# A change to a kernel

A Trainium2 kernel in Tile. Each change is traced through the code before it is run; then its result is given, and at the end why.

## The inputs

From the reference program:

~~~python
D_MODEL = 1024
BATCH = 1
SEQ = 512
DEPTH = 2
MLA_HEADS = 8
MLA_NOPE = 64
MLA_ROPE = 32
MLA_V = 64
MLA_Q_RANK = 256
MLA_KV_RANK = 128
ROPE_BASE = 10000.0
Q_BLOCK = 128
POS_MAX_OFFSET = 4096
MLSTM_HEADS = 4
MLSTM_DH = 64
MLSTM_CHUNK = 64
M_INIT = -1e30
SSD_HEADS = 4
SSD_HEADDIM = 64
SSD_GROUPS = 2
SSD_HPG = SSD_HEADS // SSD_GROUPS
SSD_STATE = 128
SSD_CONV = 5
SSD_CHUNK = 128
MLA_OUT = MLA_HEADS * MLA_V
MLSTM_W = MLSTM_HEADS * MLSTM_DH
SSD_INNER = SSD_HEADS * SSD_HEADDIM
MIX_WIDTH = MLA_OUT + MLSTM_W + SSD_INNER
SSD_CONV_DIM = SSD_INNER + 2 * SSD_GROUPS * SSD_STATE
IN_SIZES = (MLA_Q_RANK, MLA_KV_RANK, MLA_ROPE,
            MLSTM_W, MLSTM_W, MLSTM_W, MLSTM_W, 4 * MLSTM_HEADS,
            SSD_INNER, SSD_CONV_DIM, 2 * SSD_HEADS)
IN_WIDTH = sum(IN_SIZES)
N_GROUPS = 4
EXPERTS_PER_GROUP = 4
N_EXPERTS = N_GROUPS * EXPERTS_PER_GROUP
TOP_K = 2
D_EXPERT = 256
DEEPNORM_ALPHA = (2 * DEPTH) ** 0.25
DEEPNORM_BETA = (8 * DEPTH) ** -0.25
def setup_inputs(seed=0):
    out = dict(first_inputs(seed))
    for name, value in second_inputs(seed + 1).items():
        if name != "x":
            out[name + "_2"] = value
    return out
def setup_inputs(seed=0):
    import zlib
    import numpy as np
    out = dict(_drawn_inputs(seed))
    spreads = {}
    factors = {'mla_q_norm': 8.0,
     'mla_kv_norm': 8.0,
     'mlstm_norm': 6.533,
     'ssd_conv_b': 3.964,
     'ssd_d': 8.0,
     'ssd_norm': 4.462,
     'router_group_b': 5.733,
     'router_expert_b': 7.81}
    for name, (base, spread) in spreads.items():
        noise = np.random.default_rng([zlib.crc32(name.encode()), seed]).standard_normal(out[name].shape)
        drawn = base * np.exp(spread * noise) if base else spread * noise
        out[name] = __import__('jax').numpy.asarray(drawn.astype(out[name].dtype))
    for name, factor in factors.items():
        out[name] = (out[name] * factor).astype(out[name].dtype)
    return out
~~~

## The kernel

This version passes the check below. Parts that the changes do not touch are left out, as marked.

~~~python
import math
from contextlib import ExitStack
import numpy as np
import concourse.bass as bass
import concourse.tile as tile
from concourse import mybir
from concourse._compat import with_exitstack
from concourse.masks import make_identity
F32 = mybir.dt.float32
F16 = mybir.dt.float16
BF16 = mybir.dt.bfloat16
I32 = mybir.dt.int32
AF = mybir.ActivationFunctionType
ALU = mybir.AluOpType
AX = mybir.AxisListType
PSUM = bass.MemoryType.PSUM
DRAM = bass.MemoryType.DRAM
P = 128
T = 512
NT = 4
# ... lines 21 to 26 left out
NEXP = 16
# ... lines 28 to 35 left out
class Kern:
    EW = 6
    def __init__(self, ctx, tc, ap, out, tap=None):
        self.ctx, self.tc, self.nc, self.ap, self.out = ctx, tc, tc.nc, ap, out
        self.tap = tap or (lambda *a: None)
        p = lambda name, bufs, **k: ctx.enter_context(self.pool(name, bufs, **k))
        self.cst = p("cst", 1)
        self.wst = p("wst", 2)
        self.wsp = p("wsp", 4)
        self.xtp = p("xtp", 1)
        self.sm = p("sm", 2)
        self.ps = p("ps", 1, space=PSUM)
# ... lines 48 to 50 left out
    def pool(self, name, bufs=1, **k):
        return self.tc.tile_pool(name=name, bufs=bufs, reuse_waits="tile", **k)
    def acc(self, name="acc", tag=None):
        self.turn = not getattr(self, "turn", False)
# ... lines 55 to 60 stand in the diff
        nc, c = self.nc, self.cst
        self.idf = c.tile([P, P], F32, name="idf")
        make_identity(nc, self.idf)
# ... lines 64 to 81 left out
        nc.vector.tensor_copy(self.sel, sel.unsqueeze(2).to_broadcast([8, 8, P]))
    def wload(self, src, n, scale, pool=None, stage=None):
        nc = self.nc
        wsp = pool or self.wsp
        wst = self.wst
# ... lines 87 to 89 left out
        st = wst.tile([P, 2048], F32, tag="wst", name="wst", bufs=2)
        nc.sync.dma_start(st[:, :n], src)
        wh = wsp.tile([P, 2048], F16, tag="wh", name="wh")
        wl = wsp.tile([P, 2048], F16, tag="wl", name="wl")
        for a in range(0, n, 1024):
            b = min(n, a + 1024)
            nc.scalar.activation(wh[:, a:b], st[:, a:b], AF.Copy, scale=scale)
            nc.vector.scalar_tensor_tensor(wl[:, a:b], st[:, a:b], scale, wh[:, a:b],
                                           op0=ALU.mult, op1=ALU.subtract)
        return wh, wl
    def split(self, hi, lo, src, scale=1.0):
        nc = self.nc
        nc.scalar.activation(hi, src, AF.Copy, scale=scale)
        nc.vector.scalar_tensor_tensor(lo, src, scale, hi, op0=ALU.mult, op1=ALU.subtract)
# ... lines 104 to 108 left out
    def rsqrt(self, name, a, n):
        nc = self.nc
        y = self.sm.tile([P, 32], F32, tag="rs_y", name=name)[:, :n]
        q = self.sm.tile([P, 32], F32, tag="rs_q", name=name + "q")[:, :n]
        nc.vector.tensor_scalar(y.bitcast(I32), a.bitcast(I32), -0.5, float(0x5F3759DF),
                                op0=ALU.mult, op1=ALU.add)
        if n == 1:
            h = self.sm.tile([P, 1], F32, tag="rs_h", name=name + "h")
            nc.vector.tensor_scalar(h, a, -0.5, None, op0=ALU.mult)
        for _ in range(3):
            if n == 1:
                nc.vector.scalar_tensor_tensor(q, y, h, y, op0=ALU.mult, op1=ALU.mult)
            else:
                nc.vector.scalar_tensor_tensor(q, y, -0.5, y, op0=ALU.mult, op1=ALU.mult)
                nc.vector.tensor_tensor(q, q, a, op=ALU.mult)
            nc.vector.scalar_tensor_tensor(y, q, 1.5, y, op0=ALU.add, op1=ALU.mult)
        return y
    def xT_tiles(self, pool, tag):
        return [pool.tile([P, KD, T], F16, tag=tag + i, name=tag + i) for i in "hl"]
    def xT_tile(self, src, t, dst, scale):
        nc = self.nc
        ts = slice(t * P, (t + 1) * P)
        for g in range(2):
            ps = self.pso("xT")
# ... lines 133 to 137 left out
    def layernorm(self, x, src, u, g, b):
        nc = self.nc
        st = self.sm.tile([P, 2, 6], F32, name="ln_st")
        mv = self.sm.tile([P, 2], F32, name="ln_mv")
        for h in range(2):
            nc.vector.bn_stats(st[:, h, :], src[h])
        nc.vector.bn_aggr(mv, st.rearrange("p a b -> p (a b)"))
        a = self.sm.tile([P, 1], F32, name="ln_a")
        nc.vector.tensor_scalar(a, mv[:, 1:2], u * u, 1e-5, op0=ALU.mult, op1=ALU.add)
        for h in range(2):
            hs = slice(h * 512, (h + 1) * 512)
            nc.vector.scalar_tensor_tensor(x[:, hs], src[h], mv[:, 0:1], g[:, hs], op0=ALU.subtract, op1=ALU.mult)
        rs = self.rsqrt("ln_rs", a, 1)
        nc.vector.scalar_tensor_tensor(x, x, rs, b, op0=ALU.mult, op1=ALU.add)
# ... lines 152 to 160 left out
    def rms_x(self, pool, x, g):
# ... lines 162 to 164 left out
        nc.scalar.activation(xn, x, AF.Square, accum_out=a)
        nc.vector.tensor_scalar(a, a, 1.0 / D, 1e-6, op0=ALU.mult, op1=ALU.add)
        rs = self.rsqrt("xn_rs", a, 1)
        nc.vector.scalar_tensor_tensor(xn, x, rs, g, op0=ALU.mult, op1=ALU.mult)
# ... lines 169 to 182 left out
    def finish(self, nx, pool, t, x, g=None, scale=1.0):
# ... lines 184 to 192 left out
        if kind == "moe":
            xr = pool.tile([P, 2, D], F16, tag="xrow", name="xrow", bufs=2)
            nc.scalar.activation(xr[:, 0, :], x, AF.Copy)
            nc.gpsimd.tensor_tensor(xr[:, 1, :], x, xr[:, 0, :], op=ALU.subtract)
            nc.scalar.dma_start(nx["rows"][t * P:(t + 1) * P, :], xr.rearrange("p a d -> p (a d)"))
            xa = pool.tile([P, D], F32, tag="xa", name="xa", bufs=2)
# ... lines 199 to 206 left out
    def mix_part(self, pool, k, src):
        ps = self.pso("mixT")
        for t in range(NT):
            self.nc.tensor.transpose(ps[:, t * P:(t + 1) * P], src[:, t, :], self.idf)
        self.split(self.mT[0][:, k, :], self.mT[1][:, k, :], ps, AS)
    def proj_out(self, l, key, cur, nx, ln=None):
        nc, tc = self.nc, self.tc
        with self.pool("po", 1) as po:
# ... lines 215 to 220 left out
            for t in range(NT):
                x = po.tile([P, D], F32, tag="px", name="px", bufs=2)
                if ln is not None:
                    ps = [self.tm_gemm(m[0], m[1], ch[h], 512, t, "gO", res=(cur["xT"], h))
                          for h in range(2)]
                    self.layernorm(x, ps, u, lg, lb)
                else:
                    nc.scalar.dma_start(x, cur["res"][t * P:(t + 1) * P])
                    for h in range(2):
                        ps = self.tm_gemm(m[0], m[1], ch[h], 512, t, "gO")
# ... lines 231 to 236 left out
    def rope1_tables(self):
        nc, c = self.nc, self.c1
# ... lines 239 to 244 left out
        with self.pool("rp", 1) as rp:
# ... lines 246 to 254 left out
            nc.vector.tensor_scalar(nn, nn, magic, None, op0=ALU.subtract)
            c1 = 6.28125
            c2 = float(np.float32(int((2 * math.pi - c1) * 2 ** 21) / 2 ** 21))
            c3 = 2 * math.pi - c1 - c2
            for cc in (c1, c2, c3):
# ... lines 260 to 268 left out
            ps = self.pso("tabk")
# ... lines 270 to 272 left out
    def params1(self, l):
        nc, c = self.nc, self.p1
        pr = {}
        for name, n in (("gq", 2), ("gkv", 1), ("cw", 6 * 6)):
            pr[name] = c.tile([P, n], F32, name=name)
            nc.gpsimd.dma_start(pr[name], self.ap["p1_" + name][l])
        for name, n in (("gb", 24), ("alog", 8), ("mng", 256), ("sng", 256), ("sd", 4)):
            pr[name] = c.tile([P, n], F32, name=name)
            self.bcast_row(pr[name], self.ap["p1_" + name][l], n)
        return pr
    def tm_gemm(self, xh, xl, chunks, n, t, name, tag=None, res=None):
        ps = self.acc(name, tag)
        parts = [(wh, wl, k) for wh, wl, ks in chunks for k in range(ks)]
        for i, (wh, wl, k) in enumerate(parts):
            self.mm3(ps[:, :n], xh[:, i, t * P:(t + 1) * P], xl[:, i, t * P:(t + 1) * P],
                     wh[:, k * n:(k + 1) * n], wl[:, k * n:(k + 1) * n], i == 0, i == len(parts) - 1)
            if i == 0 and res is not None:
                (rh, rl), h = res
                for j in range(4):
                    c = slice(j * P, (j + 1) * P)
# ... lines 293 to 300 stand in the diff
                kk = k0 + k
                self.mm3(ps[:m, :], wh[:, k * n + c0:k * n + c0 + m], wl[:, k * n + c0:k * n + c0 + m],
                         xh[:, kk, :], xl[:, kk, :], kk == 0, kk == last)
            k0 += ks
        return ps
    def block1(self, l, cur):
        with ExitStack() as es:
            with self.pool("p1") as self.p1:
                with self.pool("p2", 2, side="right") as self.p2, self.pool("dr", 1, space=DRAM) as self.dr:
# ... lines 310 to 314 left out
    def mixer1(self, l, cur):
        p1 = self.p1
        pr = self.params1(l)
        xh, xl = cur["xT"]
# ... lines 319 to 324 left out
        cA = load("wA", None, 472)
        with r("la") as la:
            with r("qa") as self.qa:
                with r("gp") as self.gp:
                    pa = self.qa.tile([P, NT, 472], F32, name="pa")
# ... lines 330 to 336 stand in the diff
                        self.nc.scalar.activation(junk[:, :128], pa[:, t, 256:384], AF.Square,
                                                  accum_out=ss[:, 1, t:t + 1])
                    cD = load("wB", 2, 512)
                    cC = load("wB", 1, 512)
                    self.gates1(l, pr, pa)
                lat = self.mla_latents(la, pr, pa, ss)
            with r("qm") as qm, r("m1") as m1:
                with r("s1") as self.q1, r("s2") as s2:
                    sd = self.ssd_tiles()
# ... lines 346 to 358 stand in the diff
    def gates1(self, l, pr, pa):
        nc, p1 = self.nc, self.p1
        gr = self.gp.tile([P, NT, 24], F32, name="gr")
        nc.vector.tensor_tensor(gr, pa[:, :, 448:472], pr["gb"].unsqueeze(1).to_broadcast([P, NT, 24]),
# ... lines 363 to 367 left out
        z = self.gp.tile([P, NT, 16], F32, name="gz")
# ... lines 369 to 381 left out
        nc.scalar.activation(pr["alog"], pr["alog"], AF.Exp)
# ... lines 383 to 387 left out
        for j, g in ((1, 2), (3, 3)):
            nc.vector.scalar_tensor_tensor(
                mt[:, :, 32 * j:32 * j + 4], sp[:, :, 4 * g:4 * g + 4], -1.0,
                pr["alog"][:, 4 * (g - 2):4 * (g - 2) + 4].unsqueeze(1).to_broadcast([P, NT, 4]),
# ... lines 392 to 399 left out
        for nm, src in (("rowL", mt), ("rowI", mi)):
            ps = self.pso(nm)
# ... lines 402 to 406 left out
        L, I = rows
        cs_ = self.gp.tile([P, T], F32, name="cs")
        if not hasattr(self, "segf"):
            self.segf = self.c1.tile([P, T], F32, name="segf")
# ... lines 411 to 418 left out
        nc.vector.tensor_tensor(ub, I, cs_, op=ALU.subtract)
# ... lines 420 to 428 left out
        fr, br = slice(0, 32), slice(64, 96)
        cme = self.sm.tile([P, NT], F32, name="cme")
        dc = self.sm.tile([P, NT], F32, name="dc")
# ... lines 432 to 435 left out
        nc.vector.tensor_tensor(dc[fr, 1:4], cme[fr, 0:3], cme[fr, 1:4], op=ALU.subtract)
        nc.vector.tensor_tensor(dc[br, 0:3], cme[br, 1:4], cme[br, 0:3], op=ALU.subtract)
        for q, e_ in ((32, 127), (96, 0)):
            r = slice(q, q + 32)
            tot = c3[r, :, e_:e_ + 1]
            nc.vector.tensor_copy(dc[r], tot[:, :, 0])
            nc.vector.tensor_tensor(u3[r], tot.to_broadcast([32, NT, P]), c3[r], op=ALU.subtract)
# ... lines 443 to 452 left out
        nc.vector.tensor_tensor(w3[fr, 1:4], n3[fr, 1:4], cme[fr, 0:3].unsqueeze(2).to_broadcast([32, 3, P]),
                                op=ALU.add)
        nc.vector.tensor_tensor(w3[br, 0:3], n3[br, 0:3], cme[br, 1:4].unsqueeze(2).to_broadcast([32, 3, P]),
# ... lines 456 to 460 left out
        nc.vector.tensor_tensor(we.rearrange("p (c i) -> p c i", c=NT), u3,
                                cme.unsqueeze(2).to_broadcast([P, NT, P]), op=ALU.subtract)
# ... lines 463 to 465 left out
        nc.vector.tensor_tensor(
            dd, self.idf.rearrange("p (q r) -> p q r", q=4)[:, :, :4].unsqueeze(3).to_broadcast([P, 4, 4, NT]),
            dc.unsqueeze(1).unsqueeze(1).to_broadcast([P, 4, 4, NT]), op=ALU.mult)
        ones = self.gp.tile([P, P], F32, name="ones")
        nc.gpsimd.memset(ones, 1.0)
        ps = self.pso("decb")
# ... lines 472 to 474 left out
        self.ubc = p1.tile([P, NT, P], F32, name="ubc")
        self.wec = p1.tile([P, NT, 4, 4], F32, name="wec")
# ... lines 477 to 483 stand in the diff
                nc.scalar.activation(self.ubc, ps.rearrange("p (t f) -> p t f", t=NT), AF.Copy)
            elif i == 1:
# ... lines 486 to 488 left out
    def mla_latents(self, la, pr, pa, ss):
        nc, p1 = self.nc, self.qa
# ... lines 491 to 493 left out
        rs = self.rsqrt("mla_rs", a.rearrange("p a b -> p (a b)"), 8)
# ... lines 495 to 502 left out
        for t in range(NT):
            nc.scalar.activation(pa[:, t, 0:256], pa[:, t, 0:256], AF.Copy, scale=rs[:, t:t + 1])
            nc.scalar.activation(pa[:, t, 256:384], pa[:, t, 256:384], AF.Copy, scale=rs[:, 4 + t:5 + t])
        cq = [la.tile([P, 2, T], F16, name="cq%d" % i) for i in range(2)]
        ckv = [la.tile([P, 1, T], F16, name="ckv%d" % i) for i in range(2)]
        krh = [la.tile([P, T], F16, name="krh%d" % i) for i in range(2)]
        gs = p1.tile([P, 3], F32, name="gs")
# ... lines 510 to 516 stand in the diff
            if j < 2:
                self.split(cq[0][:, j], cq[1][:, j], ps, gs[:, j:j + 1])
            elif j == 2:
# ... lines 520 to 523 left out
    def mla(self, p1, l, lat):
        nc, p2 = self.nc, self.p2
# ... lines 526 to 529 left out
        for t in range(NT):
            ps = self.acc("gV")
# ... lines 532 to 537 left out
        def project(g):
            mx = p2.tile([P, NT, HG], F32, name="mx")
            for i, h in enumerate(range(g * HG, (g + 1) * HG)):
# ... lines 541 to 547 stand in the diff
                    nc.gpsimd.tensor_copy(K[h][j][64:128], krh[j][64:128])
                if h % 2 == 0:
                    kps = self.fm_gemm(ckv[0], ckv[1], wkv, 1024, h * 64, P, "gK")
                self.split(K[h][0][0:64], K[h][1][0:64], kps[64 * (h % 2):64 * (h % 2) + 64],
                           1.0 / WS_UKV)
                for t in range(NT):
                    ps = self.acc("sM")
                    nc.tensor.matmul(ps, Q[h][0][:, t * P:(t + 1) * P], K[h][0], start=True, stop=True)
                    nc.vector.tensor_reduce(mx[:, t, i:i + 1], ps, axis=AX.X, op=ALU.max)
            return self.max_rows(mx, HG)
        mrow = project(0)
        for g in range(8 // HG):
            nrow = project(g + 1) if (g + 1) * HG < 8 else None
            for i, h in enumerate(range(g * HG, (g + 1) * HG)):
                pt = self.softmax_T(
                    lambda s, ps, st: [
                        self.mm3(ps, K[h][0][:, s * P:(s + 1) * P], K[h][1][:, s * P:(s + 1) * P],
                                 Q[h][0], Q[h][1], True, False),
                        nc.tensor.matmul(ps, self.sel[:HG, i, :], mrow[:HG], start=False, stop=True)],
                    scale, [0] * NT, v[0] is None)
                o = self.pso("o")
# ... lines 569 to 575 stand in the diff
            mrow = nrow
    def max_rows(self, mx, n):
        nc = self.nc
        nc.vector.tensor_scalar(mx, mx, -1.0 / 256, None, op0=ALU.mult)
        ps = self.pso("mxT")
        for t in range(NT):
            nc.tensor.transpose(ps[:n, t * P:(t + 1) * P], mx[:, t, :], self.idf)
        mrow = self.p2.tile([8, T], F16, tag="mrow", name="mrow")
        nc.scalar.activation(mrow[:n], ps[:n], AF.Copy)
        return mrow
    def ptile(self, name="pt"):
        return self.ptp.tile([P, T], F32, tag=name, name=name, bufs=self.npt[name != "pt"])
    def softmax_T(self, scores, scale, starts, halves):
        nc, out = self.nc, []
        for s in range(NT):
# ... lines 591 to 593 left out
            e = self.ptile("pe" if halves else "pt")
            nc.scalar.activation(e[:, c:], ps[:, c:], AF.Exp, scale=scale / (AS * AS))
            if halves:
                hl = self.ptile().bitcast(F16).rearrange("p (a t) -> p a t", a=2)
                nc.scalar.activation(hl[:, 0, c:], e[:, c:], AF.Copy)
                nc.vector.tensor_tensor(hl[:, 1, c:], e[:, c:], hl[:, 0, c:], op=ALU.subtract)
# ... lines 600 to 622 left out
    def pv(self, out, terms):
        mm = self.nc.tensor.matmul
        for i, (p, b, v) in enumerate(terms):
            bs, first, last = slice(b * P, (b + 1) * P), i == 0, i == len(terms) - 1
# ... lines 627 to 632 left out
    def norm_out(self, o, stride, dv, dst):
        nc = self.nc
        o3 = o[:, :NT * stride].rearrange("p (t d) -> p t d", t=NT)
        r = self.sm.tile([P, NT, 1], F32, tag="rcp", name="rcp")
        nc.vector.reciprocal(r, o3[:, :, dv:dv + 1])
        nc.vector.tensor_tensor(dst, o3[:, :, :dv], r.to_broadcast([P, NT, dv]), op=ALU.mult)
    def ssd_tiles(self):
        p1 = self.q1
        return {"bc": p1.tile([P, 4, T], F32, name="bc"), "bt": p1.tile([P, 2, NT, P], F32, name="bt"),
                "xs": p1.tile([P, NT, 256], F32, name="xs"),
                "sz": p1.tile([P, NT, 256], F32, name="sz")}
    def ssd_conv(self, b, pr, xh, xl, cC, cD, sd, u):
# ... lines 645 to 653 stand in the diff
        nc.scalar.activation(xp[:, 2:T + 2], ps, AF.Copy, scale=u)
        y = p1.tile([P, T], F32, tag="cvy", name="cvy", bufs=1)
        nc.scalar.activation(y, xp[:, 0:T], AF.Identity, scale=cw[:, b, 0:1], bias=cw[:, b, 5:6])
# ... lines 657 to 668 stand in the diff
            if b < 2:
                nc.scalar.activation(sd["xs"][:, :, b * P:(b + 1) * P], p3, AF.Copy, scale=0.5)
            else:
                nc.scalar.activation(sd["bt"][:, b - 2], p3, AF.Copy)
# ... lines 673 to 679 stand in the diff
                    self.mm3(ps[:, :256], xh[:, kk, t * P:(t + 1) * P], xl[:, kk, t * P:(t + 1) * P],
                             wh[:, k * 512:k * 512 + 256], wl[:, k * 512:k * 512 + 256], kk == 0, kk == 7)
            th = p2.tile([P, 256], F32, tag="zth", name="zth")
            nc.scalar.activation(th, ps[:, :256], AF.Tanh, scale=0.5 * u)
            nc.vector.scalar_tensor_tensor(sz[:, t, :], th, 1.0, ps[:, :256], op0=ALU.add, op1=ALU.mult)
    def decays(self, pool, rows, h, q):
        nc = self.nc
        e = pool.tile([P, 2, NT, P], F32, tag="dk", name="dk", bufs=2)
        nc.sync.dma_start(e.rearrange("p d c i -> p (d c i)"),
                          rows[h:h + 1].rearrange("h d t -> h (d t)").partition_broadcast(P))
        for d_, m in enumerate((self.m_lt, self.m_gt)):
            nc.gpsimd.tensor_tensor(e[:, d_], e[:, d_], m.unsqueeze(1).to_broadcast([P, NT, P]), op=ALU.add)
# ... lines 692 to 695 left out
    def blocks(self, lhs, rhs):
        ps = self.pss("diag")
        for t in range(NT):
            ts = slice(t * P, (t + 1) * P)
# ... lines 700 to 703 left out
    def ssd_core(self, s2, m1, g, pr, sd, u):
        nc, p1, p2, dt = self.nc, self.q1, self.p2, self.dt
        bc, bt, xs, sz = (sd[k] for k in ("bc", "bt", "xs", "sz"))
        gc = slice(g * P, (g + 1) * P)
        B, C = bc[:, g], bc[:, 2 + g]
        xg = xs[:, :, gc].rearrange("p t (e d) -> p t e d", e=2)
        wd = s2.tile([P, NT, 2, 2], F32, name="wd")
        xw = s2.tile([P, NT, 2, P], F32, tag="xw", name="xw")
        for d_ in range(2):
            nc.vector.tensor_tensor(wd[:, :, d_], self.wec[:, :, 2 * d_ + 1, 2 * g:2 * g + 2],
                                    dt[:, :, 4 * d_ + 2 * g:4 * d_ + 2 * g + 2], op=ALU.mult)
            t3 = slice(d_, d_ + 3)
            nc.vector.tensor_tensor(xw[:, t3, d_].rearrange("p t (e d) -> p t e d", e=2), xg[:, t3],
# ... lines 717 to 723 stand in the diff
                nc.tensor.matmul(ps[:, c:c + n], bt[:, g, t], xw[:, t, a:b].rearrange("p d n -> p (d n)"),
                                 start=True, stop=True)
                for d_ in range(a, b):
                    U[t, d_] = ps[:, c:c + P]
                    c += P
        st = s2.tile([P, NT, 2, P], F32, name="sst")
        for d_ in range(2):
            ts = (1, 2, 3) if d_ == 0 else (2, 1, 0)
            step = 1 if d_ == 0 else -1
            nc.scalar.activation(st[:, ts[0], d_], U[ts[0] - step, d_], AF.Copy)
            for t in ts[1:]:
                for e in range(2):
                    ec = slice(64 * e, 64 * e + 64)
                    nc.vector.scalar_tensor_tensor(
# ... lines 738 to 743 stand in the diff
            h = 2 * g + e
            dk = self.decays(m1, self.d_nc[1], h, 1)
            w = dk[:, 0]
            nc.vector.tensor_tensor(w, w, dt[:, :, h:h + 1].to_broadcast([P, NT, P]), op=ALU.mult)
# ... lines 748 to 750 left out
            pe = s2.tile([P, T], F32, tag="spe", name="spe", bufs=2)
# ... lines 752 to 756 left out
        for e in range(2):
            h = 2 * g + e
            xv = xs[:, :, h * 64:(h + 1) * 64]
# ... lines 760 to 769 stand in the diff
                nc.tensor.matmul(ps[:, c:c + n], C[:, t * P:(t + 1) * P],
                                 st[:, t, a:b].rearrange("p d n -> p (d n)"), start=True, stop=True)
                r = self.flo[:, t, 2 * a + 1:2 * b:2, 2 * g:2 * g + 2]
                nc.vector.tensor_tensor(ti[:, t, a:b].rearrange("p d (e n) -> p d e n", e=2),
                                        ps[:, c:c + n].rearrange("p (d e n) -> p d e n", d=b - a, e=2),
                                        r.unsqueeze(3).to_broadcast([P, b - a, 2, 64]), op=ALU.mult)
# ... lines 776 to 779 left out
        a = self.sm.tile([P, NT], F32, tag="ssda", name="ssda")
        for t in range(NT):
            sq = p2.tile([P, P], F32, tag="dg", name="ssq")
            nc.scalar.activation(sq, yg[:, t], AF.Square, accum_out=a[:, t:t + 1])
        nc.vector.tensor_scalar(a, a, 1.0 / 128, 1e-6, op0=ALU.mult, op1=ALU.add)
        rs = self.rsqrt("ssd_rs", a, NT)
# ... lines 786 to 817 stand in the diff
            self.qs = p1.tile([P, 2, T], F32, tag="mqs", name="mqs", bufs=2)
            for j in range(2):
                nc.sync.dma_start(self.qs[64 * j:64 * j + 64].rearrange("p d t -> p (d t)"),
                                  self.d_wi[h + j:h + j + 1].rearrange("h d t -> h (d t)").partition_broadcast(64))
            for d_ in range(2):
                ts = slice(P * (1 - d_), P * (4 - d_))
                nc.vector.tensor_tensor(self.qs[:, d_, ts], self.qs[:, d_, ts], q[i][:, ts], op=ALU.mult)
            self.mst = p1.tile([P, NT, 2, 66], F32, tag="mst", name="mst", bufs=2)
        vw = p1.tile([P, NT, 2, 66], F32, tag="vw", name="vw", bufs=1)
        for d_ in range(2):
# ... lines 828 to 834 stand in the diff
            nc.tensor.matmul(ps[:, c:c + n], kt[:, i, t], vw[:, t, a:b].rearrange("p d n -> p (d n)"),
                             start=True, stop=True)
            for d_ in range(a, b):
                U[t, d_] = ps[r, c:c + 66]
                c += 66
        for d_ in range(2):
            ts = (1, 2, 3) if d_ == 0 else (2, 1, 0)
            step = 1 if d_ == 0 else -1
            nc.scalar.activation(self.mst[r, ts[0], d_], U[ts[0] - step, d_], AF.Copy)
            for t in ts[1:]:
                nc.vector.scalar_tensor_tensor(self.mst[r, t, d_], self.mst[r, t - step, d_],
                                               self.dec[r, 2 * d_, h, t - step:t - step + 1], U[t - step, d_],
                                               op0=ALU.mult, op1=ALU.add)
        dk = self.decays(p1, self.d_nc[0], h, 0)
        ps = self.blocks(k[i][r], q[i][r])
        for d_ in range(2):
            e = dk[:, d_].rearrange("p c i -> p (c i)")
            nc.vector.tensor_tensor(e, ps, e, op=ALU.mult)
            o = self.pso("lo")
            for t in range(NT):
                inter = self.DST[t][0] <= d_ < self.DST[t][1]
                c = slice(t * 66, t * 66 + 65)
# ... lines 857 to 861 left out
            den = self.sm.tile([P, NT, 1], F32, tag="den", name="den")
            nc.vector.tensor_scalar(den, o3[:, :, 64:65], -1.0, None, op0=ALU.mult)
            nc.vector.tensor_tensor(den, den, o3[:, :, 64:65], op=ALU.max)
# ... lines 865 to 895 stand in the diff
        nc.vector.tensor_scalar(self.tri, self.m_gt, 0.0, None, op0=ALU.is_lt)
        self.ones_h = c.tile([P, P], F16, name="ones_h")
# ... lines 898 to 907 left out
    def first_max(self, mp, v, name):
# ... lines 909 to 912 left out
        rev = self.rev4.unsqueeze(1).to_broadcast([P, NT, 4])
        nc.vector.tensor_reduce(m, v, axis=AX.X, op=ALU.max)
        nc.vector.tensor_tensor(oh, v, m.to_broadcast([P, NT, 4]), op=ALU.is_equal)
        nc.vector.tensor_tensor(oh, oh, rev, op=ALU.mult)
        nc.vector.tensor_reduce(k, oh, axis=AX.X, op=ALU.max)
        nc.vector.tensor_tensor(oh, oh, k.to_broadcast([P, NT, 4]), op=ALU.is_equal)
        return oh, m
    def moe(self, l, cur):
        nc, tc = self.nc, self.tc
        with ExitStack() as es:
            mp = es.enter_context(self.pool("mp", 1))
            m2 = es.enter_context(self.pool("m2", 2))
            xh, xl = cur["xT"]
# ... lines 926 to 933 left out
            ps = self.pso("rlog")
            for t in range(NT):
                for k in range(KD):
                    self.mm3(ps[:, 20 * t:20 * t + 20], xh[:, k, t * P:(t + 1) * P], xl[:, k, t * P:(t + 1) * P],
                             wrh[:, k], wrl[:, k], k == 0, k == KD - 1)
            lg = mp.tile([P, NT, 20], F32, name="lg")
            nc.vector.scalar_tensor_tensor(lg, ps[:, :80].rearrange("p (t e) -> p t e", t=NT),
                                           1.0 / (AS * WS_IN), rb.unsqueeze(1).to_broadcast([P, NT, 20]),
# ... lines 942 to 944 left out
            nc.vector.tensor_tensor(ge, lg[:, :, 0:4], gm.to_broadcast([P, NT, 4]), op=ALU.subtract)
            nc.scalar.activation(ge, ge, AF.Exp)
            gp = mp.tile([P, NT, 1], F32, name="gp")
            nc.vector.tensor_reduce(gp, ge, axis=AX.X, op=ALU.add)
            nc.vector.reciprocal(gp, gp)
            sel = mp.tile([P, NT, 4], F32, name="esel")
            tmp = mp.tile([P, NT, 4], F32, name="etmp")
            for g in range(4):
                dst = sel if g == 0 else tmp
                nc.vector.tensor_tensor(dst, lg[:, :, 4 + 4 * g:8 + 4 * g],
                                        oh[:, :, g:g + 1].to_broadcast([P, NT, 4]), op=ALU.mult)
                if g:
                    nc.vector.tensor_tensor(sel, sel, tmp, op=ALU.add)
            o1, e1 = self.first_max(mp, sel, "e1")
            s2 = mp.tile([P, NT, 4], F32, name="s2")
            nc.vector.scalar_tensor_tensor(s2, o1, NEG, sel, op0=ALU.mult, op1=ALU.add)
            o2, e2 = self.first_max(mp, s2, "e2")
            w2 = mp.tile([P, NT, 1], F32, name="w2")
            w1 = mp.tile([P, NT, 1], F32, name="w1")
            nc.vector.tensor_tensor(w2, e2, e1, op=ALU.subtract)
# ... lines 965 to 969 left out
            nc.vector.tensor_tensor(s2, o1, o2, op=ALU.add)
            nc.vector.tensor_tensor(o1, o1, w1.to_broadcast([P, NT, 4]), op=ALU.mult)
            nc.vector.tensor_tensor(o2, o2, w2.to_broadcast([P, NT, 4]), op=ALU.mult)
# ... lines 973 to 976 left out
            for g in range(4):
                og = oh[:, :, g:g + 1].to_broadcast([P, NT, 4])
                nc.vector.tensor_tensor(msk[:, :, 4 * g:4 * g + 4], s2, og, op=ALU.mult)
                nc.vector.tensor_tensor(cmb[:, :, 4 * g:4 * g + 4], o1, og, op=ALU.mult)
            nc.vector.tensor_copy(mskh, msk)
            ps = self.pso("pos")
# ... lines 983 to 1017 left out
            chunks = [(e, i) for e in range(NEXP) for i in range(3)]
# ... lines 1019 to 1050 left out
            def front(e):
# ... lines 1052 to 1056 left out
                for i in range(2):
                    pt = self.pso("xgT", F16, 1024)
# ... lines 1059 to 1092 left out
        ps = self.acc("gu", "acc")
# ... lines 1094 to 1099 left out
    def expert_out(self, m2, ps, dn, c, put):
        nc = self.nc
        us = 1.0 / (AS * WS_IN)
        th = m2.tile([P, 256], F32, tag="eth", name="eth")
# ... lines 1104 to 1106 left out
        pt = self.pss("hT")
# ... lines 1108 to 1151 left out
    def mix2(self, l, cur):
        nc, b1 = self.nc, self.b1
        xh, xl = cur["xT"]
# ... lines 1155 to 1197 left out
        def dput(h, ot):
            i, m = divmod(h, 2)
            for half, o in enumerate(ot):
# ... lines 1201 to 1203 left out
                if m == 0 and half == 0:
                    self.mo = b1.tile([P, NT, P], F32, tag="mo", name="mo")
# ... lines 1206 to 1213 left out
            if m == 1:
                d = self.mo
                a = self.sm.tile([P, NT], F32, tag="dss", name="dss")
                sq = self.p2.tile([P, P], F32, tag="dsq", name="dsq", bufs=1)
# ... lines 1218 to 1220 left out
                rs = self.rsqrt("d_rs", a, NT)
# ... lines 1222 to 1234 left out
    def put_head(self, k, h, o):
        if h % 2 == 0:
            self.mo = self.b1.tile([P, NT, P], F32, tag="mo", name="mo")
# ... lines 1238 to 1240 left out
    def diff_lambda(self, l):
# ... lines 1242 to 1245 left out
        pr = b1.tile([P, 2, 64], F32, name="lpp")
# ... lines 1247 to 1250 left out
        nc.vector.tensor_reduce(s, pr, axis=AX.X, op=ALU.add)
# ... lines 1252 to 1269 left out
    def heads_T(self, src, tag, name, bufs):
        nc = self.nc
        o = self.p2.tile([P, 2, T], F16, tag=tag, name=name, bufs=bufs)
        pt = self.pso(name + "p", F16, 1024)
# ... lines 1274 to 1278 left out
    def qk_heads(self, xh, xl, ch, tab, norm, all_q, u):
        nc, p2 = self.nc, self.p2
        ra = p2.tile([P, 2, NT, 4, 64], F32, tag="ra", name="ra", bufs=2)
        st = p2.tile([P, 2, NT, 4, 128], F16, tag="qst", name="qst", bufs=1)
        ss = self.sm.tile([P, 2, NT, 4], F32, tag="qkss", name="qkss")
        for t in range(NT):
            ps = self.tm_gemm(xh, xl, ch, 512, t, "gqk", "acc")
            self.rope(ra[:, :, t], ps, tab, t, 2, 4)
            if norm:
                sq = p2.tile([P, 512], F32, tag="rsq", name="rsq")
                nc.scalar.activation(sq, ps, AF.Square, scale=u)
                nc.vector.tensor_reduce(ss[:, :, t], sq.rearrange("p (a h d) -> p a h d", a=2, h=4),
                                        axis=AX.X, op=ALU.add)
        if norm:
            s_ = ss.rearrange("p a t h -> p (a t h)")
            nc.vector.tensor_scalar(s_, s_, 1.0 / 64, 1e-6, op0=ALU.mult, op1=ALU.add)
            rs = self.rsqrt("qk_rs", s_, 32)
# ... lines 1296 to 1326 left out
    def idx_key(self, xh, xl, ch, tab, u, iw):
        nc, p2 = self.nc, self.p2
        st = p2.tile([P, NT, 2, 128], F16, tag="lst", name="ist", bufs=1)
# ... lines 1330 to 1337 left out
        nc.scalar.activation(hi, ra.unsqueeze(2).to_broadcast([P, NT, 2, 64]), AF.Copy, scale=sc)
# ... lines 1339 to 1341 left out
    def idx_scores(self, iq, ik, iw):
        nc, p2 = self.nc, self.p2
# ... lines 1344 to 1377 left out
    def attend(self, qk, nh, v, vs, mask, put):
        nc, p2 = self.nc, self.p2
# ... lines 1380 to 1394 left out
        for h in range(nh):
# ... lines 1396 to 1407 left out
            pt = self.softmax_T(scores, scale, [s * P for s in range(NT)], vs[h] >= v[3])
# ... lines 1409 to 1418 left out
    def ffn2(self, l, cur):
        nc, tc = self.nc, self.tc
        with ExitStack() as es:
# ... lines 1422 to 1425 left out
            xh, xl = cur["xT"]
            us = 1.0 / (AS * WS_IN)
            for c in range(11):
                ch = [self.wload(self.ap["w_gu2"][l, c, h], 2048, WS_IN) + (4,) for h in range(2)]
                for j in range(2):
# ... lines 1431 to 1433 left out
                    th = f2.tile([P, T], F32, tag="fth", name="fth")
# ... lines 1435 to 1492 left out
def prepare(inp):
# ... lines 1494 to 1504 left out
    cq,ckv,kr,mq,mk,mv,mo,mg,sz,sx,sd=[np.arange(off[j],off[j+1]) for j in range(11)]
# ... lines 1506 to 1539 left out
    mq,mk,mv,dq,dk,dv,sq,sk,sv,iq,ik,iw=[np.arange(o2[j],o2[j+1]) for j in range(12)]
# ... lines 1541 to 1570 left out
~~~

## The check

Each version is built for the chip and then run in the instruction-level simulator with its race detector on. The run must end, and the outputs must be finite and agree with the reference within bounds. A version can fail by a data race, a semaphore race, a deadlock, NaN or inf, wrong values, a read of memory that it has not written, or a refusal by the build. The simulator fills memory that was never written with NaN and refuses most reads of bytes that still belong to an earlier tile. Tile gives a tile its slot at its first write; tiles of one tag take their slots in the order in which the code first writes them, while other ready work may be reordered; a deadlock over slots is found when the kernel is built.

## Change 1, to the kernel above

~~~diff
--- before.py
+++ after.py
@@ -55,6 +55,8 @@
         return self.ps.tile([P, 512], F32, tag=tag or ("acc" if self.turn else "acm"), name=name, bufs=2)
     def pss(self, name="pss"):
         return self.ps.tile([P, 512], F32, tag="s", name=name, bufs=2)
+    def psx(self, name="psx"):
+        return self.ps.tile([P, 512], F32, tag="acm", name=name, bufs=2)
     def pso(self, name="pso", dt=F32, n=512):
         return self.ps.tile([P, n], dt, tag="o", name=name, bufs=2)
     def consts(self):
@@ -293,8 +295,8 @@
                     self.mm3(ps[:, c], rh[:, 4 * h + j, t * P:(t + 1) * P], rl[:, 4 * h + j, t * P:(t + 1) * P],
                              self.al[0], self.al[1], False, False)
         return ps
-    def fm_gemm(self, xh, xl, chunks, n, c0, m, name):
-        ps = self.acc(name)
+    def fm_gemm(self, xh, xl, chunks, n, c0, m, name, tag=None):
+        ps = self.acc(name, tag)
         k0, last = 0, sum(c[2] for c in chunks) - 1
         for wh, wl, ks in chunks:
             for k in range(ks):
@@ -330,7 +332,7 @@
                     ss = p1.tile([P, 2, NT], F32, name="ss")
                     junk = self.gp.tile([P, 256], F32, tag="g4", name="junk")
                     for t in range(NT):
-                        ps = self.tm_gemm(xh, xl, cA, 472, t, "gA")
+                        ps = self.tm_gemm(xh, xl, cA, 472, t, "gA", "acc")
                         self.nc.scalar.activation(pa[:, t, :], ps[:, :472], AF.Copy, scale=u)
                         self.nc.scalar.activation(junk[:, :256], pa[:, t, 0:256], AF.Square,
                                                   accum_out=ss[:, 0, t:t + 1])
@@ -346,13 +348,20 @@
                     for b in (2, 4, 0, 3, 5, 1):
                         self.ssd_conv(b, pr, xh, xl, cC, cD, sd, u)
                     self.ssd_gate(xh, xl, cC, sd, u)
-                    for g in range(2):
-                        self.ssd_core(s2, m1, g, pr, sd, u)
+                    c0, c1 = (self.ssd_core(s2, m1, g, pr, sd, u) for g in range(2))
+                    for c in (c0, c1, c0, c1, c0, c1, c0, c1):
+                        next(c, None)
                 cE = load("wB", 3, 512)
                 cB = load("wB", 0, 512)
                 ml = self.mlstm_proj(qm, pr, xh, xl, cE, cB, u)
+                mo = [self.p2.tile([P, NT, P], F32, tag="mo", name="mo", bufs=2) for i in range(2)]
+                og = ml[-1]
                 for h in range(4):
-                    self.mlstm_head(m1, h, *ml)
+                    self.mlstm_head(m1, h, mo[h // 2], *ml)
+                    if h > 1:
+                        (self.mlstm_norm(0, mo[0], og) if h == 2 else self.mix_part(p1, 4, mo[0]))
+                self.mlstm_norm(1, mo[1], og)
+                self.mix_part(p1, 5, mo[1])
                 with r("ml") as p:
                     self.ptp, self.npt = p, (6, 2)
                     self.mla(p, l, lat)
@@ -477,7 +486,7 @@
         self.flo = p1.tile([P, NT, 4, 4], F32, name="flo")
         quad = lambda x: x.rearrange("p (t q r) -> p t q r", t=NT, q=4)[:, :, :, :4]
         for i, src in enumerate((ub, we, mm_)):
-            ps = self.pso("colT")
+            ps = self.psx("colT")
             for t in range(NT):
                 nc.tensor.transpose(ps[:, t * P:(t + 1) * P], src[:, t * P:(t + 1) * P], self.idf)
             if i == 0:
@@ -510,7 +519,7 @@
         nc.vector.tensor_scalar(gs[:, 0:2], pr["gq"], AS, None, op0=ALU.mult)
         nc.vector.tensor_scalar(gs[:, 2:3], pr["gkv"], AS, None, op0=ALU.mult)
         for j in range(4):
-            ps = self.pso("cT")
+            ps = self.psx("cT")
             for t in range(NT):
                 src = kr[:, t, :] if j == 3 else pa[:, t, j * P:(j + 1) * P]
                 nc.tensor.transpose(ps[:, t * P:(t + 1) * P], src, self.idf)
@@ -541,7 +550,7 @@
                 Q[h] = [p1.tile([P, T], F16, tag="mq%d" % i, name="mlaq%d" % i, bufs=4) for i in range(2)]
                 K[h] = [p1.tile([P, T], F16, tag="mk%d" % i, name="mlak%d" % i, bufs=4) for i in range(2)]
                 ps = self.fm_gemm(cq[0], cq[1], wq, 1024, h * P, P, "gQ")
-                tmp = p2.tile([P, T], F32, tag="tmp", name="qtmp", bufs=3)
+                tmp = p2.tile([P, T], F32, tag="tmp", name="qtmp", bufs=2)
                 nc.vector.tensor_tensor(tmp, ps, self.tab, op=ALU.mult)
                 self.split(Q[h][0], Q[h][1], tmp, 1.0 / WS_UQ)
                 for j in range(2):
@@ -569,7 +578,7 @@
                 for t in range(NT):
                     self.pv(o[:, t * 66:t * 66 + 65], [(pt[s], t, self.value(v, s, h)) for s in range(NT)])
                 if h % 2 == 0:
-                    mx_ = p2.tile([P, T], F32, tag="tmp", name="mo", bufs=3).rearrange("p (t d) -> p t d", t=NT)
+                    mx_ = p2.tile([P, NT, P], F32, tag="mo", name="mo", bufs=2)
                 self.norm_out(o, 66, 64, mx_[:, :, 64 * (h % 2):64 * (h % 2) + 64])
                 if h % 2:
                     self.mix_part(p1, h // 2, mx_)
@@ -645,9 +654,9 @@
         nc, p1, p2 = self.nc, self.q1, self.p2
         cw = pr["cw"].rearrange("p (b k) -> p b k", b=6)
         if b < 2:
-            ps = self.fm_gemm(xh, xl, cC, 512, 256 + b * P, P, "gx")
+            ps = self.fm_gemm(xh, xl, cC, 512, 256 + b * P, P, "gx", "acc")
         else:
-            ps = self.fm_gemm(xh, xl, cD, 512, (b - 2) * P, P, "gBC")
+            ps = self.fm_gemm(xh, xl, cD, 512, (b - 2) * P, P, "gBC", "acc")
         xp = p1.tile([P, T + 4], F32, tag="cvx", name="cvx", bufs=2)
         nc.gpsimd.memset(xp[:, 0:2], 0.0)
         nc.gpsimd.memset(xp[:, T + 2:T + 4], 0.0)
@@ -657,12 +666,12 @@
         for k in range(1, 5):
             nc.vector.scalar_tensor_tensor(y, xp[:, k:k + T], cw[:, b, k:k + 1], y,
                                            op0=ALU.mult, op1=ALU.add)
-        th = p2.tile([P, T], F32, tag="tmp", name="cvt", bufs=3)
+        th = p2.tile([P, T], F32, tag="tmp", name="cvt", bufs=2)
         nc.scalar.activation(th, y, AF.Tanh, scale=0.5)
         dst = y if b < 2 else sd["bc"][:, b - 2]
         nc.vector.scalar_tensor_tensor(dst, th, 1.0, y, op0=ALU.add, op1=ALU.mult)
         if b < 4:
-            pt = self.pso("xsT")
+            pt = self.psx("xsT")
             for t in range(NT):
                 nc.tensor.transpose(pt[:, t * P:(t + 1) * P], dst[:, t * P:(t + 1) * P], self.idf)
             p3 = pt.rearrange("p (t f) -> p t f", t=NT)
@@ -673,7 +682,7 @@
     def ssd_gate(self, xh, xl, cC, sd, u):
         nc, p2, sz = self.nc, self.p2, sd["sz"]
         for t in range(NT):
-            ps = self.acc("gz")
+            ps = self.acc("gz", "acc")
             for c, (wh, wl, ks) in enumerate(cC):
                 for k in range(ks):
                     kk = 4 * c + k
@@ -717,7 +726,7 @@
                                     wd[:, t3, d_].unsqueeze(3).to_broadcast([P, 3, 2, 64]), op=ALU.mult)
         U = {}
         for half in range(2):
-            ps, c = self.pso("ssU"), 0
+            ps, c = self.psx("ssU"), 0
             for t in (2 * half, 2 * half + 1):
                 a, b = self.SRC[t]
                 n = (b - a) * P
@@ -738,6 +747,7 @@
                         st[:, t, d_, ec], st[:, t - step, d_, ec],
                         self.dec[:, 2 * d_ + 1, 2 * g + e, t - step:t - step + 1], U[t - step, d_][:, ec],
                         op0=ALU.mult, op1=ALU.add)
+        yield
         ps = self.blocks(B, C)
         o = self.pso("so")
         for e in range(2):
@@ -760,10 +770,11 @@
             nc.vector.scalar_tensor_tensor(xv, xv, pr["sd"][:, h:h + 1],
                                            o.rearrange("p (t e d) -> p t e d", t=NT, e=2)[:, :, e],
                                            op0=ALU.mult, op1=ALU.add)
+        yield
         yg = xs[:, :, gc]
         ti = s2.tile([P, NT, 2, P], F32, tag="xw", name="sti")
         for half in range(2):
-            ps, c = self.pso("ssI"), 0
+            ps, c = self.psx("ssI"), 0
             for t in (2 * half, 2 * half + 1):
                 a, b = self.DST[t]
                 n = (b - a) * P
@@ -786,32 +797,34 @@
         for t in range(NT):
             nc.vector.scalar_tensor_tensor(yg[:, t], yg[:, t], rs[:, t:t + 1], pr["sng"][:, gc],
                                            op0=ALU.mult, op1=ALU.mult)
+        yield
         self.mix_part(p1, 6 + g, yg)
     def mlstm_proj(self, p1, pr, xh, xl, cE, cB, u):
         nc = self.nc
         q, k = [], []
         kt = p1.tile([P, 2, NT, P], F32, name="mkt")
         for i in range(4):
-            ps = self.fm_gemm(xh, xl, cE, 512, i * P, P, "gE")
+            ps = self.fm_gemm(xh, xl, cE, 512, i * P, P, "gE", "acc")
             x = p1.tile([P, T], F32, name="ml%d" % i)
             nc.scalar.activation(x, ps, AF.Copy, scale=u if i < 2 else u / 8.0)
             (q if i < 2 else k).append(x)
             if i >= 2:
-                pt = self.pso("mkT")
+                pt = self.psx("mkT")
                 for t in range(NT):
                     nc.tensor.transpose(pt[:, t * P:(t + 1) * P], x[:, t * P:(t + 1) * P], self.idf)
                 nc.scalar.activation(kt[:, i - 2], pt.rearrange("p (t f) -> p t f", t=NT), AF.Copy)
         v = p1.tile([P, NT, 4, 66], F32, name="mv")
         nc.gpsimd.memset(v[:, :, :, 64:66], 1.0)
         og = p1.tile([P, NT, 256], F32, name="og")
+        mng = pr["mng"]
+        nc.vector.tensor_scalar(mng, mng, 0.5, None, op0=ALU.mult)
         for t in range(NT):
-            ps = self.tm_gemm(xh, xl, cB, 512, t, "gvo")
+            ps = self.tm_gemm(xh, xl, cB, 512, t, "gvo", "acc")
             nc.scalar.activation(v[:, t, :, 0:64], ps[:, 0:256].rearrange("p (h d) -> p h d", h=4), AF.Copy, scale=u)
             nc.scalar.activation(og[:, t, :], ps[:, 256:512], AF.Tanh, scale=0.5 * u)
-        mng = p1.tile([P, 256], F32, name="mngh")
-        nc.vector.tensor_scalar(mng, pr["mng"], 0.5, None, op0=ALU.mult)
-        return q, k, kt, v, og, mng
-    def mlstm_head(self, p1, h, q, k, kt, v, og, mng):
+            nc.vector.scalar_tensor_tensor(og[:, t, :], og[:, t, :], 1.0, mng, op0=ALU.add, op1=ALU.mult)
+        return q, k, kt, v, og
+    def mlstm_head(self, p1, h, mo, q, k, kt, v, og):
         nc, p2 = self.nc, self.p2
         i, r = h // 2, slice(64 * (h % 2), 64 * (h % 2) + 64)
         if h % 2 == 0:
@@ -828,7 +841,7 @@
             t3 = slice(d_, d_ + 3)
             nc.vector.tensor_tensor(vw[:, t3, d_], v[:, t3, h],
                                     self.wec[:, t3, 2 * d_, h:h + 1].to_broadcast([P, 3, 66]), op=ALU.mult)
-        ps, c, U = self.pso("mlU"), 0, {}
+        ps, c, U = self.psx("mlU"), 0, {}
         for t in range(NT):
             a, b = self.SRC[t]
             n = (b - a) * 66
@@ -865,31 +878,29 @@
             nc.vector.tensor_tensor(den, den, self.flo[:, :, 2 * d_, h:h + 1], op=ALU.max)
             nc.vector.reciprocal(den, den)
             if d_ == 0:
-                if h % 2 == 0:
-                    self.mo = p2.tile([P, T], F32, tag="tmp", name="mo", bufs=3).rearrange("p (t d) -> p t d", t=NT)
-                hs = self.mo[:, :, 64 * (h % 2):64 * (h % 2) + 64]
+                hs = mo[:, :, 64 * (h % 2):64 * (h % 2) + 64]
                 nc.vector.tensor_tensor(hs, o3[:, :, :64], den.to_broadcast([P, NT, 64]), op=ALU.mult)
             else:
                 tmp = p2.tile([P, NT, 64], F32, tag="ltmp", name="ltmp", bufs=1)
                 nc.vector.tensor_tensor(tmp, o3[:, :, :64], den.to_broadcast([P, NT, 64]), op=ALU.mult)
                 nc.vector.tensor_tensor(hs, hs, tmp, op=ALU.add)
-        mu = self.sm.tile([P, NT], F32, tag="lmu", name="lmu")
-        va = self.sm.tile([P, NT], F32, tag="lva", name="lva")
-        nc.vector.tensor_reduce(mu, hs, axis=AX.X, op=ALU.add)
+    def mlstm_norm(self, i, mo, og):
+        nc, p2 = self.nc, self.p2
+        m4 = mo.rearrange("p t (e d) -> p t e d", e=2)
+        mu = self.sm.tile([P, NT, 2], F32, tag="lmu", name="lmu")
+        va = self.sm.tile([P, NT, 2], F32, tag="lva", name="lva")
+        nc.vector.tensor_reduce(mu, m4, axis=AX.X, op=ALU.add)
         nc.vector.tensor_scalar(mu, mu, 1.0 / 64, None, op0=ALU.mult)
-        nc.vector.tensor_tensor(hs, hs, mu.unsqueeze(2).to_broadcast([P, NT, 64]), op=ALU.subtract)
+        nc.vector.tensor_tensor(m4, m4, mu.unsqueeze(3).to_broadcast([P, NT, 2, 64]), op=ALU.subtract)
         for t in range(NT):
-            sq = p2.tile([P, 64], F32, tag="lsq", name="lsq")
-            nc.scalar.activation(sq, hs[:, t], AF.Square, accum_out=va[:, t:t + 1])
+            for e in range(2):
+                sq = p2.tile([P, 64], F32, tag="lsq", name="lsq")
+                nc.scalar.activation(sq, m4[:, t, e], AF.Square, accum_out=va[:, t, e:e + 1])
+        va = va.rearrange("p t e -> p (t e)")
         nc.vector.tensor_scalar(va, va, 1.0 / 64, 1e-5, op0=ALU.mult, op1=ALU.add)
-        rs = self.rsqrt("ml_rs", va, NT)
-        hc = slice(64 * h, 64 * h + 64)
-        for t in range(NT):
-            nc.vector.scalar_tensor_tensor(hs[:, t], hs[:, t], rs[:, t:t + 1], mng[:, hc],
-                                           op0=ALU.mult, op1=ALU.mult)
-        nc.vector.scalar_tensor_tensor(hs, og[:, :, hc], 1.0, hs, op0=ALU.add, op1=ALU.mult)
-        if h % 2:
-            self.mix_part(p1, 4 + h // 2, self.mo)
+        rs = self.rsqrt("ml_rs", va, 2 * NT).rearrange("p (t e) -> p t e", t=NT)
+        nc.vector.tensor_tensor(m4, m4, rs.unsqueeze(3).to_broadcast([P, NT, 2, 64]), op=ALU.mult)
+        nc.vector.tensor_tensor(mo, mo, og[:, :, P * i:P * i + P], op=ALU.mult)
     def moe_consts(self):
         nc, c = self.nc, self.c1
         self.tri = c.tile([P, P], F16, name="tri")
~~~

### Trace

1. The diff, in order.
 - `psx`: a PSUM getter on tag "acm", two slots. `fm_gemm` gains `tag`.
 - gA goes to "acc". `ssd_core` becomes a generator, and two of them run in the order c0, c1, four times over.
 - `mo` becomes two [128,4,128] tiles (tag "mo", p2, bufs 2), with norm and `mix_part` moved out of `mlstm_head`.
 - colT, cT, xsT, ssU, ssI, mkT and mlU move from "o" to "acm". "tmp" goes from 3 to 2 slots. `mx_` moves to "mo".
 - gx, gBC, gz, gE and gvo go to "acc".
 - `ssd_core` gains three `yield`s: after the scan, after the diagonal part, and before `mix_part`.
 - `pr["mng"]` is halved in place and folded into `og`. `mlstm_norm` normalises two heads at once.

2. Do four rounds of `next` finish each generator? Three yields make four segments: states, diagonal, inter-block plus norm, `mix_part`. The tuple holds each generator four times, and the last call gets `None` at the end. `c0, c1 = (... for g in range(2))` unpacks two generators, with g bound when each is made. Every segment runs.

3. Is `mo` written before it is read? Heads 0 and 1 write halves 0:64 and 64:128 of mo[0] through `hs`. The d_=0 product is the first write, and d_=1 adds to it. `mlstm_norm(0, ...)` comes after head 2 and `mix_part(p1, 4, mo[0])` after head 3. mo[1] is filled by heads 2 and 3, then normed and mixed. Two slots hold both, and the MLA `mx_` tiles take them in order after release. Nothing is read early.

4. Is the norm arithmetic equal? `m4` is [128,4,2,64]; `mu` and `va` are [128,4,2]. `rsqrt` runs with n = 8, on the branch that multiplies by `a` [128,8]. The old result was hs·rs·(mng/2)·(1+tanh). The new `og` is (tanh+1)·mng/2, sliced `P*i:P*i+P`, which is heads 2i and 2i+1. The values agree. `pr["mng"]` is reloaded per layer by `params1`, so it is halved once. All operands are SBUF on VectorE or ScalarE, with at most three free dims.

5. Does the new "acm" use collide with accumulation? Each psx tile is two-slotted, its matmuls are single-shot or transposes, and Tile orders reuse by tile release. The Trainium skill's PSUM page says `first_mm` clears the whole bank's bits for the quadrants written. ssU's two blocks are each start and stop, so nothing accumulates across them. This closes.

6. How does the interleave treat the slots of `s2`? First segment:
 - `wd = s2.tile(..., name="wd")`
 - `xw = s2.tile(..., tag="xw")`
 - two ssU tiles
 - `st = s2.tile([P, NT, 2, P], F32, name="sst")`

 None of the s2 tiles here gives `bufs`, so the pool default applies. The pool is opened as `r("s2")`; the definition of `r` is in left-out lines. The printed evidence: `def pool(self, name, bufs=1, **k)` defaults to one, `r` receives only a name, and s2's "spe" asks for `bufs=2` explicitly, as do "dk", "mqs", "mst" and "cvx" in other `r` pools. That points to one slot. It is not proof, since "vw" and "cvy" state `bufs=1`.

7. First round with one slot each. c0: wd0, xw0, U0a and U0b (both acm slots), then st0 by the copy and scan. U0a and U0b are released after the scan. c1: wd1 waits for wd0's readers, which are done in segment 1. xw1 waits for the U0 matmuls, also done. U1a and U1b take the two acm slots. Then `nc.scalar.activation(st[:, ts[0], d_], U[...])` is st1's first write, and it needs the sst slot of st0.

8. When is st0 released? After its last reader, which now lies in c0's third segment: `nc.tensor.matmul(ps[:, c:c + n], C[:, ...], st[:, t, a:b]...)`. Before the change that reader was written before st1; now it comes after it.

9. Could the scheduler run that reader ahead of st1? Its output is `self.psx("ssI")`, tag "acm", two slots. In code order the acm tiles are U0a, U0b, U1a, U1b, ssI0a, ssI0b. The second segment takes `pss`, tag "s", and `pso("so")`, tag "o", so no slot relief comes from there. ssI0a needs U1a or U1b released. Both are read only by st1's copy and scan, and U1's matmuls do not wait for st1, so they hold both slots.

10. The loop closes: st1's write waits for st0's release; st0's release waits for the ssI0 matmul; that waits for a U1 slot; U1 is released by st1's writes. Under one sst slot no ordering breaks this, because tiles of one tag are first written in code order. With two sst slots st1 proceeds, U1 frees, and the third segment runs.

11. Is "xw" a second loop? Order: xw0, xw1, sti0, sti1. sti0 waits for xw1's readers, the U1 matmuls, which can run. sti0's readers lie in its own segment, so sti1 can follow. No loop. "spe" (two slots) is used within each second segment and drains in order.

12. Remaining places: `tmp` at two slots has users `cvt` and `qtmp`, each consumed in its own step. SBUF: "tmp" falls by 2 KiB, "mo" adds 4 KiB and `mngh` leaves 1 KiB, so growth is small; the total cannot be formed.

13. Weighing. Values, reads and PSUM use close. The one exposed place is the single `sst` slot now needed live for both groups, joined with the move of ssU and ssI onto the same two acm slots. If `r` opens s2 with one buffer, as the explicit `bufs=2` entries suggest, the build is expected to find a slot cycle on every schedule. A two-buffer `r` would let the version through.

Verdict before the run: it deadlocks (chance of passing: 32 in 100).

### Result

The version deadlocked.

~~~text
DeadlockException: Deadlock detected!
Tile sst_1029 (needed by I-1030, InstActivation from kernel.py::742) is waiting for a slot of tag 'sst' (without tag= or offset=, a tile's tag is its name) of pool 's2' (bufs=1); all of that tag's slots are held by sst_1006.
Tile ssI_1149 (needed by I-1150, InstMatmult from kernel.py::781) is waiting for a slot of tag 'acm' of pool 'ps' (bufs=2); all of that tag's slots are held by ssU_1023, ssU_1026.
Tile dk_1667 (needed by I-1668, InstDMACopy from kernel.py::697) is waiting for a slot of tag 'dk' (without tag= or offset=, a tile's tag is its name) of pool 'm1' (bufs=2); all of that tag's slots are held by dk_1535, dk_1598.
Tile vw_1584 (needed by I-1585, InstTensorTensor from kernel.py::842) is waiting for a slot of tag 'vw' (without tag= or offset=, a tile's tag is its name) of pool 'm1' (bufs=1); all of that tag's slots are held by vw_1521.
Tile gQ_1914 (needed by I-1915, InstMatmult from kernel.py::108) is waiting for a slot of tag 'acc' of pool 'ps' (bufs=2); all of that tag's slots are held by gV_1885, gV_1897.
Tile wh_3015 (needed by I-3017, InstActivation from kernel.py::98) is waiting for a slot of tag 'wh' (without tag= or offset=, a tile's tag is its name) of pool 'wsp' (bufs=4); all of that tag's slots are held by wh_1870, wh_1878, wh_2999, wh_3007.
Tile wst_3726 (needed by I-3727, InstDMACopy from kernel.py::93) is waiting for a slot of tag 'wst' (without tag= or offset=, a tile's tag is its name) of pool 'wst' (bufs=2); all of that tag's slots are held by wst_3013, wst_3021.
If the tiles on a line above must be live at the same time, raise bufs= for their tag or give some of them another tag.
  line 1578, in kernel: with tile.TileContext(nc) as tc:
~~~

## Trying a fix

Steps 8 to 10 found this loop: sst_1029 waits on sst_1006, whose reader fills ssI_1149; that waits on ssU_1023 and ssU_1026, held for sst_1029. Both states need slots; m1's idle "mqs" pair matches their 4 KiB. The later lines likely queue behind.

~~~diff
--- before.py
+++ after.py
@@ -736,5 +736,5 @@
                     U[t, d_] = ps[:, c:c + P]
                     c += P
-        st = s2.tile([P, NT, 2, P], F32, name="sst")
+        st = m1.tile([P, NT, 2, P], F32, tag="mqs", name="sst", bufs=2)
         for d_ in range(2):
             ts = (1, 2, 3) if d_ == 0 else (2, 1, 0)
~~~

The second state takes the other slot, its scan frees both ssU tiles, and each ssI can follow. `mqs` already has two 4 KiB slots in m1 and its first own write comes after both groups in code, so the patch adds no space and takes 4 KiB off s2. The later qs tiles wait for the ssI matmuls, which do not depend on them. A hidden space overrun from the larger "mo" remains the main risk. Chance of passing: 85 in 100.

The patched version passed the check.

The run confirms that with both states live the build finds no cycle and the checks pass; the patched version was not run on a chip. The patch cures the fault and keeps the interleave. It gives up an overlap: the first two "mqs" tiles of `mlstm_head` now wait for the last reads of the two states, where those slots stood free before. A second "sst" slot in s2 would avoid that wait, for 4 KiB more than change 1 takes and 8 KiB more than the patch.

## Why change 1 failed

The rule, from the message: a tile waits while all slots of its tag are held. A slot comes free only after the last use of its tile, and the build deadlocks where the last use of every tile that holds one of those slots itself waits, through other tiles, for the tile that waits. Here the last read of the first `st` fills an "ssI" tile, whose "acm" slot is held by group 1's ssU tiles until the second `st` is written. Before the change, `for g in range(2)` put all of group 0, its last read of `st` included, before group 1's first write, so one slot was enough.

On a chip. The build stops while the instructions are being ordered, so no program exists and nothing reaches a chip.

The trace in hindsight. The verdict before the run was right. Steps 6 to 10 decided it, and they hold. Step 6 inferred one slot from the explicit `bufs=2` entries, with the definition of `r` left out; the message settles that. Step 13's condition, that two buffers let the version through, is borne out only in that two live states pass; a two-buffer s2 pool was not run. Step 11's finding that "xw" forms no loop agrees with the patched version, which leaves that tag alone.

To carry over. When a loop over groups becomes interleaved generators, check for each tag whether a later group's first write now precedes the last use of the tiles that hold all its slots, and whether those last uses wait, through a slot of another tag or through data, on that write. If they do not, other ready work may be reordered and the slot can come free.
